# A change to a kernel

A Trainium2 kernel in raw Bass. Each change is traced through the code before it is run; then its result is given, and at the end why.

## The inputs

From the reference program:

~~~python
D_MODEL = 1024
BATCH = 1
SEQ = 256
DEPTH = 2
N_MOD = 6
EPS = 1e-6
SSM_EXPAND = 2
SSM_D_INNER = SSM_EXPAND * D_MODEL
SSM_HEAD_DIM = 64
SSM_HEADS = SSM_D_INNER // SSM_HEAD_DIM
SSM_GROUPS = 4
SSM_STATE = 128
SSM_CONV = 4
SSM_CHUNK = 128
SSM_CONV_DIM = SSM_D_INNER + 2 * SSM_GROUPS * SSM_STATE
ATT_HEAD_DIM = 64
ATT_KV_HEADS = D_MODEL // ATT_HEAD_DIM
ATT_PATTERNS = ((128, 1), (512, 4), (2048, 16))
ATT_GROUPS = len(ATT_PATTERNS)
ATT_Q_HEADS = ATT_GROUPS * ATT_KV_HEADS
ATT_WIDTH = ATT_KV_HEADS * ATT_HEAD_DIM
REL_BUCKETS = 32
REL_MAX_DIST = 2048
HY_SIZES = (SSM_D_INNER, SSM_CONV_DIM, SSM_HEADS, ATT_Q_HEADS * ATT_HEAD_DIM, ATT_WIDTH, ATT_WIDTH)
HY_SPLITS = tuple(int(v) for v in np.cumsum(HY_SIZES)[:-1])
HY_IN_DIM = sum(HY_SIZES)
HY_OUT_DIM = SSM_D_INNER + ATT_WIDTH
CONV_WIDTH = 31
FFN_HIDDEN = -(-8 * D_MODEL // (3 * 256)) * 256
N_EVEN = (DEPTH + 1) // 2
N_ODD = DEPTH // 2
GRID_W = 64
CTX_LEN = 256
N_MIXERS = 2
NORM_EPS = 1e-6
def setup_inputs(seed=0):
    out = dict(first_inputs(seed))
    for name, value in second_inputs(seed + 1).items():
        if name != "x":
            out[name + "_2"] = value
    return out
def setup_inputs(seed=0):
    import zlib
    import numpy as np
    out = dict(_drawn_inputs(seed))
    spreads = {}
    factors = {'hy_conv_b': 8.0,
     'hy_d_skip': 3.451,
     'hy_ssm_norm_g': 4.3,
     'rel_table': 8.0,
     'cv_b_pw1': 8.0,
     'cv_b_dw': 7.63,
     'cv_ln_g': 4.998,
     'cv_ln_b': 8.0,
     'cv_b_pw2': 8.0,
     'norm_g_2': 3.548,
     'rwkv_w1_2': 8.0,
     'rwkv_w2_2': 8.0,
     'rwkv_a0_2': 8.0,
     'rwkv_k_k_2': 3.28,
     'rwkv_k_a_2': 3.434,
     'rwkv_lnx_g_2': 7.622,
     'rwkv_lnx_b_2': 8.0,
     'mla_q_norm_g_2': 8.0,
     'mla_w_qb_2': 3.243,
     'mla_kv_norm_g_2': 8.0}
    for name, (base, spread) in spreads.items():
        noise = np.random.default_rng([zlib.crc32(name.encode()), seed]).standard_normal(out[name].shape)
        drawn = base * np.exp(spread * noise) if base else spread * noise
        out[name] = __import__('jax').numpy.asarray(drawn.astype(out[name].dtype))
    for name, factor in factors.items():
        out[name] = (out[name] * factor).astype(out[name].dtype)
    return out
~~~

## The kernel

This version passes the check below. Parts that the changes do not touch are left out, as marked.

~~~python
import math
from contextlib import ExitStack
import numpy as np
import concourse.bass as bass
from concourse import mybir
F32 = mybir.dt.float32
U8 = mybir.dt.uint8
I32 = mybir.dt.int32
ACT = mybir.ActivationFunctionType
ALU = mybir.AluOpType
AX = mybir.AxisListType.X
P = 128
D = 1024
T = 256
KT = D // P
RING = 4
SLOT = KT * 512
# ... lines 18 to 21 left out
HEADS = 32
ST_Z, ST_XS, ST_B, ST_C, ST_Q, ST_K, ST_V = 0, 16, 32, 36, 40, 64, 72
NY = 80
# ... lines 25 to 31 stand in the diff
              ("kvg", 2), ("rw", 9 * 9)]
PAR = {}
NPAR = 0
for _name, _n in _PAR_SIZES:
# ... lines 36 to 40 left out
FIRST = {}
NSLOTS = 0
for _name, _n in _SLOTS:
    FIRST[_name] = NSLOTS
# ... lines 45 to 51 left out
class Steps:
    def __init__(self, eng, sem, done=0):
        self.eng, self.sem, self.done, self.n = eng, sem, done, 0
    def __call__(self, ins):
        self.n += 1
        ins.then_inc(self.sem, 1)
        self.eng.wait_ge(self.sem, self.done + self.n)
# ... lines 59 to 62 left out
def wait_slot(k, eng, n, turn=0):
    eng.wait_ge(k.slot_landed[n % RING], turn * 16 + 16 * (n // RING + 1))
def load_ahead(k, sp, first, count):
    def one(n, turn):
        sp.wait_ge(k.slot_used, turn * RING + (n + 1))
        sp.dma_start(k.ring[:, n % RING, :], k.stream[turn * RING + (n + RING)]).then_inc(
            k.slot_landed[n % RING], 16)
    count = min(count, NSLOTS - RING - first)
    turns = count // RING
# ... lines 72 to 80 left out
def ring_tile(k, n, kt, col, width=P):
    return k.ring[:, n % RING, kt * 512 + col:kt * 512 + col + width]
def row(k, name, i=0, n=1):
    c = PAR[name] + i
# ... lines 85 to 112 stand in the diff
            load_ahead(k, sp, first, RING)
# ... lines 114 to 155 stand in the diff
    count = len(jobs)
    with ExitStack() as ctx:
# ... lines 158 to 160 left out
        summed = ctx.enter_context(nc.semaphore("norm_summed"))
        step = ctx.enter_context(nc.semaphore("norm_step"))
        rooted = ctx.enter_context(nc.semaphore("norm_rooted"))
        block = ctx.enter_context(nc.Block())
        half = nt // 2
        @block.scalar
        def _(act):
# ... lines 168 to 170 left out
            for n in range(count):
                act.wait_ge(step, n + 1)
                nc.scalar.activation(rstd[:, n, :], rstd[:, n, :], ACT.Sqrt).then_inc(rooted, 1)
            for n, (src, scale, bias, dst) in enumerate(jobs):
                if bias is not None:
                    act.wait_ge(step, count + 2 * n + 2)
# ... lines 177 to 208 left out
def stage_scales(nc, k, pairs):
    with ExitStack() as ctx:
        block = ctx.enter_context(nc.Block())
        @block.vector
        def _(dve):
            for out, sc, g in pairs:
                nc.vector.scalar_tensor_tensor(out, sc, 1.0, g, ALU.add, ALU.mult)
def slot_products(k, pe, n, turn, rhs, outs, kts=range(KT), start=True, stop=True, width=P):
    wait_slot(k, pe, n, turn)
    for i, out in enumerate(outs):
        for kt in kts:
# ... lines 220 to 251 stand in the diff
        def _(sp):
            sp.dma_start(wdt[:], a["wdt"]).then_inc(wdt_landed, 16)
            load_ahead(k, sp, first, 20)
        @block.gpsimd
        def _(pool):
            pool.dma_start(mod_w, a["mod_rest"][0]).then_inc(mod_landed, 16)
            def load(t, j):
                pool.wait_ge(mod_half, t * RING + (j + 1))
                pool.dma_start(mod_w, a["mod_rest"][t * RING + (j + 1)]).then_inc(mod_landed, 16)
# ... lines 261 to 263 left out
            for j in range(3 * RING, 4 * RING - 1):
                load(0, j)
# ... lines 266 to 272 stand in the diff
                    mm = pe.matmul(k.psum[7][:, c * HEADS:(c + 1) * HEADS], h[:, kt, c * P:(c + 1) * P],
                                   wdt[:, kt, :], start=(kt == 0), stop=(kt == KT - 1))
            mm.then_inc(dt_done, 1)
            def one(t, j, t0, mod, conv):
                pe.wait_ge(stored_dve, t * RING + (RING * t0 + j + 1))
                pe.wait_ge(stored_act, t * RING + (RING * t0 + j + 1))
# ... lines 279 to 293 stand in the diff
            dve.wait_ge(dt_done, 1)
# ... lines 295 to 319 stand in the diff
                dve.wait_ge(stored_dve, t * 2 + (2 + 4 + p // 2 + 1))
                done = 6 * p
                for tap in range(4):
                    for e in range(2):
                        i = t * (2 * RING) + (2 * p + e)
                        src = y[:, bass.ds(i + ST_XS, 1), :]
                        dst = acc[:, e:e + 1, :]
                        def w(c):
                            return k.par[:, bass.ds(i * 5 + (PAR["conv"] + c), 1)]
                        if tap == 0:
                            dve.wait_ge(conv_stored, t * (2 * RING) + (2 * p + e + 1))
                            ins = nc.vector.tensor_scalar(dst, src, w(3), w(4), ALU.mult, ALU.add)
                        else:
                            ins = nc.vector.scalar_tensor_tensor(
                                dst[:, :, tap:], src[:, :, :T - tap], w(3 - tap), dst[:, :, tap:], ALU.mult, ALU.add)
                        ins.then_inc(conv_summed if tap == 3 else conv_step, 1)
                    if tap < 3:
                        done += 2
                        dve.wait_ge(conv_step, t * (6 * RING) + done)
            def one(t, j, t0, mod, conv):
# ... lines 340 to 344 left out
                dve.wait_ge(k.slot_used, t * RING + (first + n + 1))
                nc.vector.tensor_copy(y[:, bass.ds(t * 16 + 4 * n, 2), :],
                                      k.psum[2 * (j % 2)][:]).then_inc(stored_dve, 1)
            over_phases(dve, one)
# ... lines 349 to 355 stand in the diff
                if conv:
                    p = RING * (t0 - 2) + j
                    for e in range(2):
                        act.wait_ge(conv_summed, t * (2 * RING) + (2 * p + e + 1))
                        nc.scalar.activation(y[:, bass.ds(t * (2 * RING) + (2 * p + e + ST_XS), 1), :],
                                             acc[:, e:e + 1, :], ACT.Silu).then_inc(conv_stored, 1)
# ... lines 362 to 371 stand in the diff
                for q in range(4):
                    nc.scalar.activation(y[:, 4 * q:4 * q + 4, :], y[:, 4 * q:4 * q + 4, :], ACT.Silu)
            over_phases(act, one, gates)
DT, DA, ACS, TOTAL, DT_END = range(5)
def stage_dt(nc, k, a, dtok, hd):
    with ExitStack() as ctx:
        hrow = ctx.enter_context(nc.sbuf_tensor("headrow", [P, 2, HEADS], F32))
        w = ctx.enter_context(nc.sbuf_tensor("dt_work", [P, 8, 2 * HEADS], F32))
        landed = ctx.enter_context(nc.semaphore("headrow_landed"))
        step = ctx.enter_context(nc.semaphore("dt_step"))
        done = ctx.enter_context(nc.semaphore("dt_act"))
        summed = ctx.enter_context(nc.semaphore("dt_summed"))
        dt_ready = ctx.enter_context(nc.semaphore("dt_ready"))
        block = ctx.enter_context(nc.Block())
# ... lines 386 to 391 left out
        def _(sp):
            sp.dma_start(hrow[:], a["headrow"].rearrange("p (r h) -> p r h", r=2)).then_inc(landed, 16)
# ... lines 394 to 404 left out
        def _(pe):
            pe.wait_ge(step, 11)
            pe.matmul(k.psum[0][:, 0:64], const(k, "tri"), hd[:, DA, :], start=True, stop=True)
            pe.matmul(k.psum[1][:, 0:64], const(k, "ones"), hd[:, DA, :], start=True, stop=True).then_inc(summed, 1)
# ... lines 409 to 440 left out
        def sem(name):
            return ctx.enter_context(nc.semaphore("ssd_" + name))
# ... lines 443 to 458 left out
        block = ctx.enter_context(nc.Block())
# ... lines 460 to 573 left out
        block = ctx.enter_context(nc.Block())
        @block.vector
        def _(dve):
            for lo, hi in ((0, 4), (4, 8), (8, 12), (12, 16)):
                nc.vector.tensor_tensor(y[:, ST_XS + lo:ST_XS + hi, :], y[:, ST_XS + lo:ST_XS + hi, :],
                                        y[:, lo:hi, :], ALU.mult)
# ... lines 580 to 587 left out
        landed = ctx.enter_context(nc.semaphore("bias_landed"))
# ... lines 589 to 591 left out
        block = ctx.enter_context(nc.Block())
        @block.sync
        def _(sp):
            sp.dma_start(rel[:], a["rel_table"]).then_inc(landed, 16)
            sp.dma_start(onehot[:], a["bias_onehot"]).then_inc(landed, 16)
            sp.dma_start(neg[:], a["bias_neg"]).then_inc(landed, 16)
            sp.wait_ge(masked, 1)
            sp.dma_start(table, flat[:]).then_inc(kept, 16)
            sp.wait_ge(kept, 16)
        @block.tensor
        def _(pe):
            pe.wait_ge(landed, 48)
            pe.matmul(k.psum[0][0:48, 0:384], rel[:], onehot[:], start=True, stop=True).then_inc(looked_up, 1)
        @block.vector
        def _(dve):
            dve.wait_ge(looked_up, 1)
            nc.vector.tensor_tensor(flat[:], k.psum[0][0:48, 0:384], neg[:], ALU.add).then_inc(masked, 1)
# ... lines 609 to 615 left out
        def sem(name):
            return ctx.enter_context(nc.semaphore("att_" + name))
        half = sb("half", [P, 6])
# ... lines 619 to 621 left out
        bias = y[:, 0:12, :].rearrange("p (u e g) v -> p u e g v", u=2, e=2)
# ... lines 623 to 632 left out
        step = sem("step")
# ... lines 634 to 638 left out
            def _(sp):
                sp.dma_start(half[:], a["half_masks"]).then_inc(half_landed, 16)
                sp.wait_ge(half_landed, 16)
        block = ctx.enter_context(nc.Block())
# ... lines 643 to 801 left out
def stage_out(nc, k, first, rhs, gain):
    groups = 2
    per = -(-len(rhs) // KT)
    with ExitStack() as ctx:
        done = ctx.enter_context(nc.semaphore("out_done"))
        block = ctx.enter_context(nc.Block())
        @block.sync
        def _(sp):
            load_ahead(k, sp, first, groups * per)
        @block.tensor
        def _(pe):
            n = first
            for grp in range(groups):
                for part in range(per):
# ... lines 816 to 822 left out
                    mm.then_inc(k.slot_used, 1)
                    n += 1
        @block.vector
        def _(dve):
            for grp in range(groups):
                dve.wait_ge(k.slot_used, first + (grp + 1) * per)
                for i in range(4):
# ... lines 830 to 836 stand in the diff
    with ExitStack() as lay:
        hid = lay.enter_context(nc.sbuf_tensor(f"ffn_hidden{which}", [P, FT, T], F32))
        with ExitStack() as ctx:
            gate = ctx.enter_context(nc.sbuf_tensor(f"ffn_gate{which}", [P, 2, 512], F32))
# ... lines 841 to 861 stand in the diff
                for n in range(2):
                    pool.dma_start(mod_w[:, n, :], mods[n]).then_inc(mod_landed[n], 16)
                def load(j, t):
                    pool.wait_ge(mod_summed, t * RING + (j + 1))
                    pool.dma_start(mod_w[:, j % 2, :], mods[t * RING + (j + 2)]).then_inc(mod_landed[j % 2], 16)
# ... lines 867 to 869 left out
                for j in range(turns * RING, NM - 2):
                    load(j, 0)
# ... lines 872 to 935 stand in the diff
                    if j >= turns * RING:
                        mod(j + 1, 0)
                    dve.wait_ge(gated, t * RING + (j + 1))
                    nc.vector.tensor_tensor(hid[:, bass.ds(t * 8 + 2 * j, 2), :].rearrange("p a t -> p (a t)"),
# ... lines 940 to 943 left out
def stage_conformer(nc, k, a, h):
# ... lines 945 to 947 left out
    with ExitStack() as lay:
# ... lines 949 to 951 left out
        first = FIRST["pw1"]
        with ExitStack() as ctx:
            sig = sq
            diag = ctx.enter_context(nc.sbuf_tensor("cv_diag", [P, len(ON_PE), TAPS, P], F32))
            sigmoid = ctx.enter_context(nc.semaphore("cv_sigmoid"))
# ... lines 957 to 960 left out
            step = ctx.enter_context(nc.semaphore("cv_step"))
# ... lines 962 to 964 left out
            def _(sp):
                load_ahead(k, sp, first, NS)
                sp.dma_start(k.ctx[:], a["ctxt"]).then_inc(ctx_landed, 16)
                sp.wait_ge(ctx_landed, 16)
            @block.gpsimd
            def _(pool):
                nc.gpsimd.memset(u[:, :, 0:PAD], 0.0).then_inc(padded, 1)
                for n, i in enumerate(ON_PE):
                    nc.gpsimd.tensor_tensor(
                        diag[:, n, :, :], const(k, "ident").unsqueeze(1).to_broadcast([P, TAPS, P]),
                        row(k, "dw", i * (TAPS + 1), TAPS).unsqueeze(2).to_broadcast([P, TAPS, P]),
                        ALU.mult).then_inc(diag_made, 1)
# ... lines 977 to 1080 left out
        first = FIRST["pw2"]
        with ExitStack() as ctx:
            biased = ctx.enter_context(nc.semaphore("cv_biased"))
            block = ctx.enter_context(nc.Block())
            @block.sync
            def _(sp):
                load_ahead(k, sp, first, 2)
            @block.tensor
            def _(pe):
                rhs = [u[:, kt, PAD:] for kt in range(KT)]
                for j in range(2):
                    outs = [k.psum[4 * j + i][:, 0:T] for i in range(4)]
                    slot_products(k, pe, first + j, 0, rhs, outs).then_inc(k.slot_used, 1)
            @block.scalar
            def _(act):
                for m in range(KT):
                    act.wait_ge(k.slot_used, first + m // 4 + 1)
                    nc.scalar.activation(v[:, m, :], k.psum[m][:, 0:T], ACT.Identity,
                                         bias=row(k, "pw2b", m)).then_inc(biased, 1)
            @block.vector
            def _(dve):
                for m in range(KT):
                    dve.wait_ge(biased, m + 1)
                    nc.vector.scalar_tensor_tensor(k.x[:, m, :], v[:, m, :], k.mod[:, 64 + m:65 + m], k.x[:, m, :],
                                                   ALU.mult, ALU.add)
GN_EPS = 64e-5
CH = 128
# ... lines 1108 to 1115 stand in the diff
        step = ctx.enter_context(nc.semaphore("shift_step"))
        block = ctx.enter_context(nc.Block())
        @block.sync
        def _(sp):
            sp.dma_start(w1[:], a["lora_in"]).then_inc(k.w1_landed, 16)
        @block.vector
        def _(dve):
            s = Steps(dve, step)
            s(nc.vector.tensor_scalar(xs, hs, -1.0, None, ALU.mult))
            s(nc.vector.scalar_tensor_tensor(xs[:, :, 1:], hs[:, :, :T - 1], 0.5, xs[:, :, 1:], ALU.mult, ALU.add))
            s(nc.vector.scalar_tensor_tensor(xs[:, :, :T - 1], hs[:, :, 1:], 0.5, xs[:, :, :T - 1], ALU.mult,
                                             ALU.add))
def stage_rwkv_in(nc, k, h, xx, w1, lora, kept):
    R, K, V, G, W, A = range(6)
    first = FIRST["rkvg"]
# ... lines 1131 to 1140 left out
        block = ctx.enter_context(nc.Block())
        order = [(W, l0), (A, l1), (R, l0), (K, l1), (V, l0), (G, xx)]
        @block.sync
        def _(sp):
            load_ahead(k, sp, first, 4)
# ... lines 1146 to 1208 left out
        self.sem, self.n, self.seen = sem, 0, {}
# ... lines 1210 to 1264 left out
    k, rest = item[0], item[1:]
# ... lines 1266 to 1304 left out
def stage_rwkv_scan(nc, k, a, lora, kept, o):
    HALF_E = -math.exp(-0.5)
    with ExitStack() as ctx:
# ... lines 1308 to 1320 left out
        def sem(name):
            return ctx.enter_context(nc.semaphore("rw_" + name))
        MT, AKT, RBT, RKT = (in_ring(2, 2, NCH, P) for _ in range(4))
# ... lines 1324 to 1334 left out
        hs_, eh, dec = sb("half", NCH), sb("eh", NCH), sb("dec", 4)
# ... lines 1336 to 1344 left out
        HALVES = [slice(0, 64), slice(64, 128)]
# ... lines 1346 to 1377 left out
        def run(items, turns, part):
            with ExitStack() as inner:
# ... lines 1380 to 1617 left out
                def _(dve):
# ... lines 1619 to 1626 left out
                    def body(t):
# ... lines 1628 to 1631 left out
                        for i, item in enumerate(items):
# ... lines 1633 to 1790 left out
                            elif kind == "read5":
                                do(i, v.tensor_tensor(yf[:], yf[:], bonv[:], ALU.add), "ysum")
                                dst = o[:, bass.ds(t, 1), :] if turns else o[:, KT:KT + 1, :]
# ... lines 1794 to 1804 left out
def stage_rwkv_out(nc, k, o):
    first = FIRST["rwout"]
    with ExitStack() as ctx:
        block = ctx.enter_context(nc.Block())
        @block.sync
        def _(sp):
            for n in range(first, first + RING):
                sp.dma_start(k.ring[:, n % RING, :], k.stream[n]).then_inc(k.slot_landed[n % RING], 16)
            load_ahead(k, sp, first, 2)
        @block.tensor
        def _(pe):
            rhs = [o[:, 1 + kt, :] for kt in range(KT)]
            for j in range(2):
                slot_products(k, pe, first + j, 0, rhs, [k.psum[4 * j + i][:] for i in range(4)]).then_inc(
                    k.slot_used, 1)
        @block.vector
        def _(dve):
            for m in range(KT):
                dve.wait_ge(k.slot_used, first + m // 4 + 1)
                for dst, cols, c in ((k.ctx, slice(0, T), True), (k.x, slice(T, 2 * T), False)):
# ... lines 1825 to 1831 stand in the diff
    with ExitStack() as lay:
        lora = lay.enter_context(nc.sbuf_tensor("lora", [P, 2, 2, 512], F32))
# ... lines 1834 to 1846 left out
def stage_mla_in(nc, k, a, h, rope, qc, kvc, kpe, gate):
    first = FIRST["mlain"]
    X = slice(T, 2 * T)
    with ExitStack() as ctx:
        turned = ctx.enter_context(nc.sbuf_tensor("kpe_turned", [P, T], F32))
        act_evac = ctx.enter_context(nc.semaphore("mlain_act_evac"))
        step = ctx.enter_context(nc.semaphore("mlain_step"))
        b = k.psum
        block = ctx.enter_context(nc.Block())
        @block.sync
        def _(sp):
            load_ahead(k, sp, first, 4)
# ... lines 1859 to 1894 left out
        def _(dve):
            s = Steps(dve, step)
            dve.wait_ge(k.slot_used, first + 2)
            nc.vector.tensor_copy(kpe[:, 0:T], b[2][:, 0:T])
            nc.vector.tensor_tensor(kpe[:, X], b[2][:, X], rope[:, 0, :], ALU.mult)
            s(nc.vector.tensor_tensor(turned[:], b[5][:, X], rope[:, 1, :], ALU.mult))
            nc.vector.tensor_tensor(kpe[:, X], kpe[:, X], turned[:], ALU.add)
def stage_mla_up(nc, k, rope, qc, kvc, kn, v, qn, qp):
    first = FIRST["mlab"]
    with ExitStack() as ctx:
        turned = ctx.enter_context(nc.sbuf_tensor("qp_turned", [P, 4, T], F32))
        act_evac = ctx.enter_context(nc.semaphore("mlaup_act"))
        dve_evac = ctx.enter_context(nc.semaphore("mlaup_dve"))
        done = ctx.enter_context(nc.semaphore("mlaup_pe"))
        b = k.psum
        block = ctx.enter_context(nc.Block())
        @block.sync
        def _(sp):
            load_ahead(k, sp, first, 3)
# ... lines 1914 to 1949 left out
        def _(act):
            for m in range(8):
                act.wait_ge(done, m + 1)
                nc.scalar.copy(kn[:, m, :], b[m][:]).then_inc(act_evac, 1)
            act.wait_ge(k.slot_used, first + 2)
            for i in range(4):
                nc.scalar.copy(qn[:, 2 * i:2 * i + 2, :].rearrange("p i t -> p (i t)"), b[i][:])
# ... lines 1957 to 1977 left out
        def sem(name):
            return ctx.enter_context(nc.semaphore("mla_" + name))
# ... lines 1980 to 1989 left out
        turned, p_down, o_up, o_down, step = (sem(n) for n in ("turned", "p_down", "o_up", "o_down", "step"))
        TURNED0, P_DOWN0, EXPED0, O_UP0, O_DOWN0 = 4, 2, 4, U, 2
        ident = const(k, "ident")
        block = ctx.enter_context(nc.Block())
# ... lines 1994 to 2089 left out
def stage_mla(nc, k, a):
    with ExitStack() as lay:
        def sb(name, shape):
            return lay.enter_context(nc.sbuf_tensor("mla_" + name, shape, F32))
        rope, half = sb("rope", [P, 2, T]), sb("half", [P, 6])
        qc, kvc, kpe, gate = sb("qc", [P, 3, T]), sb("kvc", [P, 2, 512]), sb("kpe", [P, 512]), sb("gate", [P, KT, T])
        with nc.semaphore("mla_consts") as landed, nc.Block() as block:
            @block.sync
            def _(sp):
                sp.dma_start(rope[:], a["rope"].rearrange("p (i t) -> p i t", i=2)).then_inc(landed, 16)
                sp.dma_start(half[:], a["half_masks"]).then_inc(landed, 16)
                sp.wait_ge(landed, 32)
# ... lines 2102 to 2112 left out
def build(nc, a, out):
    with ExitStack() as top:
        k = Core()
        k.stream = a["stream"]
# ... lines 2117 to 2123 stand in the diff
        k.next_mod = top.enter_context(nc.sbuf_tensor("next_mod", [P, 2, 48], F32))
        k.gain = top.enter_context(nc.sbuf_tensor("gain", [P, 32], F32))
        k.psum = [top.enter_context(nc.psum_tensor(f"bank{b}", [P, 512], F32)) for b in range(8)]
        k.slot_landed = [top.enter_context(nc.semaphore(f"slot_landed{s}")) for s in range(RING)]
        k.slot_used = top.enter_context(nc.semaphore("slot_used"))
        k.x_landed = top.enter_context(nc.semaphore("x_landed"))
        k.w1_landed = top.enter_context(nc.semaphore("lora_in_landed"))
        k.by_pool = {n: top.enter_context(nc.semaphore(n)) for n in (
# ... lines 2132 to 2138 stand in the diff
        stage_store(nc, k, out)
def stage_clear(nc, k):
    with nc.Block() as block:
        @block.sync
        def _(sp):
            sp.sem_clear(range(k.first_stage_sem, 256))
def stage_store(nc, k, out):
    with nc.semaphore("out_stored") as stored, nc.Block() as block:
        @block.sync
        def _(sp):
            sp.dma_start(out, k.x[:]).then_inc(stored, 16)
            sp.wait_ge(stored, 16)
# ... lines 2151 to 2178 stand in the diff
            stage_ssd(nc, k, y, hd)
        stage_ssm_gate(nc, k, y)
# ... lines 2181 to 2185 left out
def _slots(w, groups=None):
    kk, n = w.shape
    kslots, nslots = -(-kk // D), -(-n // 512)
    full = np.zeros((kslots * D, nslots * 512), w.dtype)
    full[:kk, :n] = w
    return full.reshape(kslots, KT, P, nslots, 512).transpose(3, 0, 2, 1, 4).reshape(-1, P, SLOT)
def _pairs(a, b, width=256):
    n = a.shape[1] // width
    both = np.stack([a.reshape(D, n, width), b.reshape(D, n, width)], 2)
    return both.reshape(D, 2 * a.shape[1])
def _one_slot(parts):
    flat = np.concatenate([p.reshape(P, -1) for p in parts], 1)
# ... lines 2198 to 2205 stand in the diff
    w = i["hy_w_in"][0]
    s[1] = _slots(np.concatenate([w[:, :DI + CONV_DIM], w[:, DI + CONV_DIM + HEADS:]], 1))
    s += [_slots(i["rwkv_w_in_2"][0][j]) for j in range(4)] + [_slots(i["rwkv_w_out_2"][0])]
# ... lines 2209 to 2220 left out
    stream = np.concatenate(s, 0)
    assert stream.shape == (NSLOTS, P, SLOT), (stream.shape, NSLOTS)
    return stream
def _rows(*vectors):
    return np.concatenate([v.reshape(-1, P).T for v in vectors], 1)
def lay_par(i):
    conv = np.stack([*i["hy_conv_w"][0], i["hy_conv_b"][0]], 0)
    dw = np.stack([*i["cv_w_dw"][0], i["cv_b_dw"][0]], 0)
    rw = np.stack([i["rwkv_w0_2"][0, 0], i["rwkv_w0_2"][0, 1], i["rwkv_a0_2"][0, 0], i["rwkv_a0_2"][0, 1],
                   i["rwkv_k_k_2"][0], i["rwkv_k_a_2"][0], i["rwkv_r_k_2"][0].reshape(-1),
# ... lines 2231 to 2237 stand in the diff
                i["norm_g_2"][0], i["norm_g_2"][1], i["rwkv_mu_2"][0], i["final_g_2"], i["mla_q_norm_g_2"][0],
                i["mla_kv_norm_g_2"][0], tilewise(rw), np.zeros((9 * P,), rw.dtype))
    assert par.shape == (P, NPAR), (par.shape, NPAR)
# ... lines 2241 to 2272 left out
def lay_inputs(i):
    def tokens(x):
        return _cols(np.ascontiguousarray(x.reshape(T, D).T))
# ... lines 2276 to 2284 stand in the diff
    out["headrow"] = np.concatenate([np.broadcast_to(i["hy_dt_bias"][0], (P, HEADS)),
                                     np.broadcast_to(i["hy_a_log"][0], (P, HEADS))], 1)
# ... lines 2287 to 2304 left out
~~~

## The check

Each version is built for the chip and then run in the instruction-level simulator with its race detector on. The run must end, and the outputs must be finite and agree with the reference within bounds. A version can fail by a data race, a semaphore race, a deadlock, NaN or inf, wrong values, a read of memory that it has not written, or a refusal by the build. The simulator fills memory that was never written with NaN and refuses most reads of bytes that still belong to an earlier tile. The race detector takes semaphore waits and drains, with what follows from them, as order. Queue order serves between TensorE's matmuls and transposes, except in the row-tile case below; on another engine it does not order a compute instruction's write after an earlier compute instruction's read, whatever the distance. It also counts as data races, when nothing orders them, two engines on one PSUM bank and 32-partition quadrant, reads included; two matmuls from different row tiles of one tiling mode into one bank and quadrant; and two Pool instructions in which different Q7 cores both read or both write the same 16 partitions, the cores being counted from each operand's start partition. A wait on an engine's compute instruction covers its earlier compute instructions. Most reads of SBUF or PSUM bytes last written under another tensor's name are refused, padding included.

## Change 1, to the kernel above

~~~diff
--- before.py
+++ after.py
@@ -25,7 +25,7 @@
 FFN = 2816
 FT = FFN // P
 TAPS = 31
-_PAR_SIZES = [("c", 8), ("c2", 8), ("cctx", 8), ("adab0", 48), ("adab1", 48), ("modb0", 24), ("modb1", 24),
+_PAR_SIZES = [("adab0", 48), ("adab1", 48), ("modb0", 24), ("modb1", 24),
               ("nmix0", 8), ("nmix1", 8), ("nffn0", 8), ("nffn1", 8), ("final1", 8),
               ("conv", 24 * 5), ("dskip", 16), ("ssmg", 16), ("pw1b", 16), ("dw", 8 * 32), ("lng", 8),
               ("lnb", 8), ("pw2b", 8), ("norm2_0", 8), ("norm2_1", 8), ("mu", 48), ("final2", 8), ("qg", 3),
@@ -85,28 +85,28 @@
     return k.par[:, c:c + n]
 def const(k, name):
     return k.con[:, CON[name]:CON[name] + P]
-def stage_setup(nc, k, a):
+def stage_setup(nc, k, a, cvec):
     with ExitStack() as ctx:
         landed = ctx.enter_context(nc.semaphore("setup_landed"))
         silu_done = ctx.enter_context(nc.semaphore("setup_silu"))
         block = ctx.enter_context(nc.Block())
         @block.sync
         def _(sp):
+            sp.dma_start(cvec, a["cvec"][:, 0:D].to_broadcast([P, D])).then_inc(landed, 16)
+            for n in range(RING):
+                sp.dma_start(k.ring[:, n, :], k.stream[n]).then_inc(k.slot_landed[n], 16)
             sp.dma_start(k.par[:], a["par"]).then_inc(landed, 16)
             sp.dma_start(k.con[:], a["con"]).then_inc(landed, 16)
-            for n in range(RING):
-                sp.dma_start(k.ring[:, n, :], k.stream[n]).then_inc(k.slot_landed[n], 16)
             sp.dma_start(k.x[:], a["xt"]).then_inc(k.x_landed, 16)
-            sp.wait_ge(landed, 32)
+            sp.wait_ge(landed, 48)
         @block.scalar
         def _(act):
-            act.wait_ge(landed, 32)
-            nc.scalar.activation(k.cs[:], row(k, "c", 0, 24), ACT.Silu).then_inc(silu_done, 1)
+            act.wait_ge(landed, 48)
+            nc.scalar.activation(cvec, cvec, ACT.Silu).then_inc(silu_done, 1)
+def mod_tile(nc, products, w, vec, out, bias):
+    return nc.vector.tensor_tensor_reduce(products, w, vec, 1.0, bias, ALU.mult, ALU.add, out)
 def stage_mod(nc, k, first, vec, out, bias):
     with ExitStack() as ctx:
-        part = ctx.enter_context(nc.sbuf_tensor(f"mod_part{first}", [P, RING, 512], F32))
-        summed = ctx.enter_context(nc.semaphore("mod_summed"))
-        step = ctx.enter_context(nc.semaphore("mod_step"))
         block = ctx.enter_context(nc.Block())
         @block.sync
         def _(sp):
@@ -114,42 +114,14 @@
             sp.wait_ge(k.x_landed, 16)
         @block.vector
         def _(dve):
-            s = Steps(dve, step)
             for j in range(RING):
                 wait_slot(k, dve, first + j)
                 w = k.ring[:, (first + j) % RING, :]
-                for kt in range(KT):
-                    acc = part[:, j, :]
-                    if kt == 0:
-                        s(nc.vector.tensor_scalar(acc, w[:, 0:512], vec[:, 0:1], None, ALU.mult))
-                    else:
-                        ins = nc.vector.scalar_tensor_tensor(
-                            acc, w[:, kt * 512:kt * 512 + 512], vec[:, kt:kt + 1], acc, ALU.mult, ALU.add)
-                        if kt < KT - 1:
-                            s(ins)
-                        else:
-                            ins.then_inc(summed, 1)
-            dve.wait_ge(k.slot_used, first + RING)
-            nc.vector.tensor_tensor(out, k.psum[0][:, 0:4 * RING], bias, ALU.add)
-        @block.tensor
-        def _(pe):
-            for j in range(RING):
-                pe.wait_ge(summed, j + 1)
                 for q in range(4):
-                    mm = pe.matmul(k.psum[0][:, j * 4 + q:j * 4 + q + 1], part[:, j, q * P:(q + 1) * P],
-                                   const(k, "ones")[:, 0:1], start=True, stop=True)
-                mm.then_inc(k.slot_used, 1)
-def stage_mod_bias(nc, k, out, bias):
-    with nc.Block() as block:
-        @block.vector
-        def _(dve):
-            for v, dst in enumerate(out):
-                nc.vector.tensor_tensor(dst, k.next_mod[:, v, :], bias, ALU.add)
-def stage_mod_rest(nc, k):
-    with nc.Block() as block:
-        @block.vector
-        def _(dve):
-            nc.vector.tensor_tensor(k.mod[:, 16:48], k.mod[:, 16:48], row(k, "adab0", 16, 32), ALU.add)
+                    c = 4 * j + q
+                    wt = w[:, q * D:(q + 1) * D]
+                    ins = mod_tile(nc, wt, wt, vec, out[:, c:c + 1], bias[:, c:c + 1])
+                ins.then_inc(k.slot_used, 1)
 def stage_norm(nc, k, src, nt, width, scale, bias, dst, name):
     stage_norms(nc, k, [(src, scale, bias, dst)], nt, width, name)
 def stage_norms(nc, k, jobs, nt, width, name):
@@ -220,32 +192,26 @@
             mm = pe.matmul(out, ring_tile(k, n, kt, i * P), rhs[kt], start=start and kt == kts[0],
                            stop=stop and kt == kts[-1])
     return mm
-def stage_hyin(nc, k, h, y, a, dtok):
+def stage_hyin(nc, k, h, y, a, dtok, vec):
     first = FIRST["hyin"]
     mod_w = k.ctx[:].rearrange("p i t -> p (i t)")
-    vec = k.cs[:, 0:8]
     PHASES = ((0, 2, True, False), (2, 2, True, True), (4, 1, False, True))
     with ExitStack() as ctx:
         wdt = ctx.enter_context(nc.sbuf_tensor("hyin_wdt", [P, KT, HEADS], F32))
-        part = ctx.enter_context(nc.sbuf_tensor("hyin_mod_part", [P, 2, 512], F32))
         acc = ctx.enter_context(nc.sbuf_tensor("conv_acc", [P, 2, T], F32))
         def sem(name):
             return ctx.enter_context(nc.semaphore(name))
         wdt_landed, stored_dve, stored_act, dt_done = (sem(n) for n in ("wdt_landed", "hyin_stored_dve",
                                                                         "hyin_stored_act", "hyin_dt"))
         mod_landed = k.by_pool["hyin_mod_landed"]
-        mod_half, mod_step, mod_up, mod_stored = (sem("hmod_" + n) for n in ("half", "step", "up", "stored"))
+        mod_half = sem("hmod_half")
         conv_step, conv_summed, conv_stored = (sem(n) for n in ("conv_step", "conv_summed", "conv_stored"))
         block = ctx.enter_context(nc.Block())
         def over_phases(eng, one, between=None):
             for t0, turns, mod, conv in PHASES:
-                if turns > 1:
-                    with eng.Fori(0, turns) as t:
-                        for j in range(RING):
-                            one(t, j, t0, mod, conv)
-                else:
+                for t in range(turns):
                     for j in range(RING):
-                        one(0, j, t0, mod, conv)
+                        one(t, j, t0, mod, conv)
                 if between is not None and t0 == 0:
                     between()
         @block.sync
@@ -266,7 +232,6 @@
         @block.tensor
         def _(pe):
             rhs = [h[:, kt, :] for kt in range(KT)]
-            pe.sem_inc(mod_up, 2)
             pe.wait_ge(wdt_landed, 16)
             for c in range(2):
                 for kt in range(KT):
@@ -279,15 +244,6 @@
                 b = 2 * (j % 2)
                 outs = [k.psum[b + i // 2][:, (i % 2) * T:(i % 2 + 1) * T] for i in range(4)]
                 slot_products(k, pe, first + RING * t0 + j, t, rhs, outs).then_inc(k.slot_used, 1)
-                if mod and j % 2 == 1:
-                    pe.wait_ge(mod_half, t * RING + (RING * t0 + j + 1))
-                    if j == 1:
-                        pe.wait_ge(mod_stored, t + (t0 + 1))
-                    for q in range(4):
-                        mm = pe.matmul(k.psum[4][:, (j // 2) * 4 + q:(j // 2) * 4 + q + 1],
-                                       part[:, j // 2, q * P:(q + 1) * P], const(k, "ones")[:, 0:1],
-                                       start=True, stop=True)
-                    mm.then_inc(mod_up, 1)
             over_phases(pe, one)
         @block.vector
         def _(dve):
@@ -295,25 +251,13 @@
             nc.vector.tensor_copy(dtok[:], k.psum[7][:, 0:2 * HEADS])
             dve.sem_inc(stored_dve, 2)
             def half_slot(t, j, t0):
-                n = RING * t0 + j
-                dve.wait_ge(mod_landed, t * (16 * RING) + 16 * (n + 1))
-                acc_m = part[:, j // 2, :]
-                if j % 2 == 0:
-                    dve.wait_ge(mod_up, t * 2 + (n // 2 + 1))
-                else:
-                    dve.wait_ge(mod_half, t * RING + n)
-                s = Steps(dve, mod_step, t * (3 * RING) + 3 * n)
-                for q in range(4):
-                    kt = 4 * (j % 2) + q
-                    w = mod_w[:, q * 512:(q + 1) * 512]
-                    if kt == 0:
-                        ins = nc.vector.tensor_scalar(acc_m, w, vec[:, 0:1], None, ALU.mult)
-                    else:
-                        ins = nc.vector.scalar_tensor_tensor(acc_m, w, vec[:, kt:kt + 1], acc_m, ALU.mult, ALU.add)
-                    if q < 3:
-                        s(ins)
-                    else:
-                        ins.then_inc(mod_half, 1)
+                n = RING * (t + t0) + j
+                dve.wait_ge(mod_landed, 16 * (n + 1))
+                for q in range(2):
+                    c = 16 + 2 * n + q
+                    wt = mod_w[:, q * D:(q + 1) * D]
+                    ins = mod_tile(nc, wt, wt, vec, k.mod[:, c:c + 1], row(k, "adab0", c))
+                ins.then_inc(mod_half, 1)
             def convolve(t, j, t0):
                 p = RING * (t0 - 2) + j
                 dve.wait_ge(stored_act, t * 2 + (2 + 4 + p // 2 + 1))
@@ -349,7 +293,6 @@
         @block.scalar
         def _(act):
             act.sem_inc(stored_act, 2)
-            act.sem_inc(mod_stored, 1)
             act.sem_inc(conv_stored, 2)
             def one(t, j, t0, mod, conv):
                 n = RING * t0 + j
@@ -362,10 +305,6 @@
                 act.wait_ge(k.slot_used, t * RING + (first + n + 1))
                 nc.scalar.copy(y[:, bass.ds(t * 16 + 4 * n + 2, 2), :],
                                k.psum[2 * (j % 2) + 1][:]).then_inc(stored_act, 1)
-                if mod and j == RING - 1:
-                    act.wait_ge(mod_up, t * 2 + (2 * t0 + 4))
-                    nc.scalar.copy(k.mod[:, bass.ds(t * 8 + (16 + 8 * t0), 8)],
-                                   k.psum[4][:, 0:8]).then_inc(mod_stored, 1)
             def gates():
                 act.wait_ge(stored_dve, 2 + 8)
                 act.wait_ge(stored_act, 2 + 8)
@@ -830,7 +769,7 @@
                     m = grp * 4 + i
                     nc.vector.scalar_tensor_tensor(k.x[:, m, :], k.psum[m][:, 0:T], gain[:, m:m + 1], k.x[:, m, :],
                                                    ALU.mult, ALU.add)
-def stage_ffn(nc, k, h, up, down, gain, which, mods, vectors):
+def stage_ffn(nc, k, h, up, down, gain, which, mods, cvec, vectors, bias):
     count = FT // 2
     turns = count // RING
     NM, nv = 12, len(vectors)
@@ -841,21 +780,24 @@
             gated = ctx.enter_context(nc.semaphore("ffn_gated"))
             stored = ctx.enter_context(nc.semaphore("ffn_stored"))
             mod_w = ctx.enter_context(nc.sbuf_tensor(f"next_w{which}", [P, 2, SLOT], F32))
-            part = ctx.enter_context(nc.sbuf_tensor(f"next_part{which}", [P, 2, nv, 512], F32))
             mod_landed = [k.by_pool[f"ffn{which}_{i}_landed"] for i in ("even", "odd")]
             mod_summed = ctx.enter_context(nc.semaphore("mod_summed"))
-            mod_step = ctx.enter_context(nc.semaphore("mod_step"))
-            mod_up = ctx.enter_context(nc.semaphore("mod_up"))
-            mod_stored = ctx.enter_context(nc.semaphore("mod_stored"))
+            vec = ctx.enter_context(nc.sbuf_tensor(f"next_vec{which}", [P, nv, D], F32))
+            if nv > 1:
+                junk = ctx.enter_context(nc.sbuf_tensor(f"next_products{which}", [P, SLOT], F32))
+            vec_landed = ctx.enter_context(nc.semaphore("next_vec_landed"))
+            vec_ready = ctx.enter_context(nc.semaphore("next_vec_ready"))
             block = ctx.enter_context(nc.Block())
             def over_slots(eng, one):
-                with eng.Fori(0, turns) as t:
+                for t in range(turns):
                     for j in range(RING):
                         one(j, t)
                 for j in range(turns * RING, count):
                     one(j, 0)
             @block.sync
             def _(sp):
+                sp.dma_start(vec[:].rearrange("p v n -> p (v n)"), cvec.to_broadcast([P, nv * D])).then_inc(
+                    vec_landed, 16)
                 load_ahead(k, sp, up, count)
             @block.gpsimd
             def _(pool):
@@ -872,64 +814,37 @@
             @block.tensor
             def _(pe):
                 rhs = [h[:, kt, :] for kt in range(KT)]
-                pe.sem_inc(mod_up, 2)
-                def mod(j, t):
-                    pe.wait_ge(mod_summed, t * RING + (j + 1))
-                    if j % RING == 0:
-                        pe.wait_ge(mod_stored, t * nv + nv * (j // RING + 1))
-                    for v in range(nv):
-                        for q in range(4):
-                            c = (j % RING) * 4 + q
-                            mm = pe.matmul(k.psum[4 + v][:, c:c + 1], part[:, j % 2, v, q * P:(q + 1) * P],
-                                           const(k, "ones")[:, 0:1], start=True, stop=True)
-                    mm.then_inc(mod_up, 1)
                 def one(j, t):
                     pe.wait_ge(stored, t * RING + (j + 1))
                     b = 2 * (j % 2)
                     outs = [k.psum[b + i // 2][:, (i % 2) * T:(i % 2 + 1) * T] for i in range(4)]
                     slot_products(k, pe, up + j, t, rhs, outs).then_inc(k.slot_used, 1)
-                    mod(j, t)
                 over_slots(pe, one)
-                mod(NM - 1, 0)
             @block.scalar
             def _(act):
-                act.sem_inc(mod_stored, nv)
+                act.wait_ge(vec_landed, 16)
+                nc.scalar.activation(vec[:], vec[:], ACT.Silu).then_inc(vec_ready, 1)
                 def one(j, t):
                     act.wait_ge(k.slot_used, t * RING + (up + j + 1))
                     act.wait_ge(stored, t * RING + (j + 1))
                     nc.scalar.activation(gate[:, j % 2, :], k.psum[2 * (j % 2)][:], ACT.Silu).then_inc(gated, 1)
-                    if j == RING - 1:
-                        store(j, t)
-                def store(j, t):
-                    act.wait_ge(mod_up, t * RING + (j + 3))
-                    for v in range(nv):
-                        nc.scalar.copy(k.next_mod[:, v, bass.ds(t * 16 + (j - 3) * 4, 16)],
-                                       k.psum[4 + v][:, 0:16]).then_inc(mod_stored, 1)
                 over_slots(act, one)
-                store(NM - 1, 0)
             @block.vector
             def _(dve):
                 dve.sem_inc(stored, 2)
+                dve.wait_ge(vec_ready, 1)
                 def mod(j, t):
-                    dve.wait_ge(mod_landed[j % 2], t * 32 + 16 * (j // 2 + 1))
-                    dve.wait_ge(mod_up, t * RING + (j + 1))
-                    s = Steps(dve, mod_step, t * (RING * (KT - 1) * nv) + j * (KT - 1) * nv)
-                    w = mod_w[:, j % 2, :]
-                    for kt in range(KT):
-                        for v, vec in enumerate(vectors):
-                            acc = part[:, j % 2, v, :]
-                            if kt == 0:
-                                ins = nc.vector.tensor_scalar(acc, w[:, 0:512], vec[:, 0:1], None, ALU.mult)
-                            else:
-                                ins = nc.vector.scalar_tensor_tensor(
-                                    acc, w[:, kt * 512:kt * 512 + 512], vec[:, kt:kt + 1], acc, ALU.mult, ALU.add)
-                            if kt < KT - 1:
-                                ins.then_inc(mod_step, 1)
-                                s.n += 1
-                            elif v == nv - 1:
-                                ins.then_inc(mod_summed, 1)
-                        if kt < KT - 1:
-                            dve.wait_ge(mod_step, s.done + s.n)
+                    n = t * RING + j
+                    dve.wait_ge(mod_landed[j % 2], 16 * (n // 2 + 1))
+                    if n and nv > 1:
+                        dve.wait_ge(mod_summed, n)
+                    for q in range(4):
+                        c = 4 * n + q
+                        wt = mod_w[:, j % 2, q * D:(q + 1) * D]
+                        for v, dst in enumerate(vectors):
+                            ins = mod_tile(nc, wt if v == nv - 1 else junk[:, q * D:(q + 1) * D], wt, vec[:, v, :],
+                                           dst[:, c:c + 1], bias[:, c:c + 1])
+                    ins.then_inc(mod_summed, 1)
                 def one(j, t):
                     if j <= turns * RING:
                         mod(j, t)
@@ -1108,8 +1023,8 @@
 NCH = 2 * T // CH
 SH, SC, GT = 0, 8, 16
 def mod2(k, layer, part, ctx=False):
-    c = 48 * ctx + 24 * layer + part
-    return k.mod[:, c:c + 8]
+    c = 24 * layer + part
+    return k.next_mod[:, int(ctx), c:c + 8]
 def stage_shift(nc, k, a, h, xx, w1):
     hs, xs = (b[:].rearrange("p k (s t) -> p (k s) t", s=2) for b in (h, xx))
     with ExitStack() as ctx:
@@ -1825,7 +1740,6 @@
                     nc.vector.scalar_tensor_tensor(dst[:, m, :], k.psum[m][:, cols],
                                                    mod2(k, 0, GT, c)[:, m:m + 1], dst[:, m, :], ALU.mult, ALU.add)
 def second_block(nc, k, a):
-    stage_mod_bias(nc, k, [k.mod[:, 0:48], k.mod[:, 48:96]], row(k, "modb0", 0, 48))
     stage_scales(nc, k, [(k.gain[:, 8 * i:8 * i + 8], mod2(k, i // 2, SC, i % 2 == 1),
                           row(k, f"norm2_{i // 2}", 0, 8)) for i in range(4)])
     kept = nc.dram_tensor("rwkv_projections", (KT + 1, P, 4, 512), F32).ap()
@@ -2117,7 +2031,6 @@
         k.ring = top.enter_context(nc.sbuf_tensor("ring", [P, RING, SLOT], F32))
         k.par = top.enter_context(nc.sbuf_tensor("par", [P, NPAR], F32))
         k.con = top.enter_context(nc.sbuf_tensor("con", [P, NCON], F32))
-        k.cs = top.enter_context(nc.sbuf_tensor("cs", [P, 24], F32))
         k.x = top.enter_context(nc.sbuf_tensor("x", [P, KT, T], F32))
         k.ctx = top.enter_context(nc.sbuf_tensor("ctx", [P, KT, T], F32))
         k.mod = top.enter_context(nc.sbuf_tensor("mod", [P, 96], F32))
@@ -2132,7 +2045,6 @@
             "hyin_mod_landed", "ffn0_even_landed", "ffn0_odd_landed", "ffn1_even_landed", "ffn1_odd_landed",
             "proj_even_kept", "proj_odd_kept", "proj_spare_kept")}
         k.first_stage_sem = max(m.num for m in k.by_pool.values()) + 1
-        stage_setup(nc, k, a)
         first_block(nc, k, a)
         stage_clear(nc, k)
         second_block(nc, k, a)
@@ -2151,28 +2063,29 @@
 def first_block(nc, k, a):
     with ExitStack() as lay:
         h = lay.enter_context(nc.sbuf_tensor("h", [P, KT, T], F32))
-        stage_mod(nc, k, FIRST["mod0"], k.cs[:, 0:8], k.mod[:, 0:16], row(k, "adab0", 0, 16))
-        stage_scales(nc, k, [(k.gain[:, 0:8], k.mod[:, 8:16], row(k, "nmix0", 0, 8))])
-        stage_norm(nc, k, k.x[:], KT, T, k.gain[:, 0:8], k.mod[:, 0:8], h, "mix0")
-        stage_hybrid(nc, k, a, h)
+        with nc.sbuf_tensor("y", [P, NY, T], F32) as y:
+            vec = y[:, ST_V:ST_V + 4, :].rearrange("p i t -> p (i t)")
+            stage_setup(nc, k, a, vec)
+            stage_mod(nc, k, FIRST["mod0"], vec, k.mod[:, 0:16], row(k, "adab0", 0, 16))
+            stage_scales(nc, k, [(k.gain[:, 0:8], k.mod[:, 8:16], row(k, "nmix0", 0, 8))])
+            stage_norm(nc, k, k.x[:], KT, T, k.gain[:, 0:8], k.mod[:, 0:8], h, "mix0")
+            stage_hybrid(nc, k, a, h, y, vec)
         stage_scales(nc, k, [(k.gain[:, 8:16], k.mod[:, 32:40], row(k, "nffn0", 0, 8))])
         stage_norm(nc, k, k.x[:], KT, T, k.gain[:, 8:16], k.mod[:, 24:32], h, "ffn0")
-        stage_ffn(nc, k, h, FIRST["up0"], FIRST["down0"], k.mod[:, 40:48], 0, a["mod_stream"][0], [k.cs[:, 0:8]])
-        stage_mod_bias(nc, k, [k.mod[:, 48:96]], row(k, "adab1", 0, 48))
+        stage_ffn(nc, k, h, FIRST["up0"], FIRST["down0"], k.mod[:, 40:48], 0, a["mod_stream"][0], a["cvec"][:, 0:D], [k.mod[:, 48:96]],
+                  row(k, "adab1", 0, 48))
         stage_scales(nc, k, [(k.gain[:, 0:8], k.mod[:, 56:64], row(k, "nmix1", 0, 8)),
                              (k.gain[:, 8:16], k.mod[:, 80:88], row(k, "nffn1", 0, 8))])
         stage_norm(nc, k, k.x[:], KT, T, k.gain[:, 0:8], k.mod[:, 48:56], h, "mix1")
         stage_conformer(nc, k, a, h)
         stage_norm(nc, k, k.x[:], KT, T, k.gain[:, 8:16], k.mod[:, 72:80], h, "ffn1")
         stage_ffn(nc, k, h, FIRST["up1"], FIRST["down1"], k.mod[:, 88:96], 1, a["mod_stream"][1],
-                  [k.cs[:, 8:16], k.cs[:, 16:24]])
+                  a["cvec"][:, D:3 * D], [k.next_mod[:, 0, :], k.next_mod[:, 1, :]], row(k, "modb0", 0, 48))
         stage_norm(nc, k, k.x[:], KT, T, row(k, "final1", 0, 8), None, k.x, "final1")
-def stage_hybrid(nc, k, a, h):
+def stage_hybrid(nc, k, a, h, y, vec):
     with ExitStack() as lay:
-        y = lay.enter_context(nc.sbuf_tensor("y", [P, NY, T], F32))
         dtok = lay.enter_context(nc.sbuf_tensor("dtok", [P, 2 * HEADS], F32))
-        stage_hyin(nc, k, h, y, a, dtok)
-        stage_mod_rest(nc, k)
+        stage_hyin(nc, k, h, y, a, dtok, vec)
         with ExitStack() as inner:
             hd = inner.enter_context(nc.sbuf_tensor("headvals", [P, 8, 2 * HEADS], F32))
             stage_dt(nc, k, a, dtok, hd)
@@ -2198,8 +2111,11 @@
     out = np.zeros((1, P, SLOT), flat.dtype)
     out[0, :, :flat.shape[1]] = flat
     return out
+def _turned(w):
+    n = w.shape[1] // P
+    return w.T.reshape(n // 4, 4, P, D).transpose(0, 2, 1, 3).reshape(n // 4, P, SLOT)
 def lay_stream(i):
-    s = [_slots(i["ada_w"][0][:, :2 * D]), None, _slots(i["hy_w_out"][0]),
+    s = [_turned(i["ada_w"][0][:, :2 * D]), None, _slots(i["hy_w_out"][0]),
          _slots(_pairs(i["ffn_w_gate"][0], i["ffn_w_up"][0])), _slots(i["ffn_w_down"][0]),
          _slots(_pairs(*np.split(i["cv_w_pw1"][0], 2, 1))), _slots(i["cv_w_pw2"][0]),
          _slots(_pairs(i["ffn_w_gate"][1], i["ffn_w_up"][1])), _slots(i["ffn_w_down"][1])]
@@ -2231,7 +2147,7 @@
                    i["rwkv_lnx_g_2"][0], i["rwkv_lnx_b_2"][0]], 0)
     def tilewise(m):
         return m.reshape(m.shape[0], -1, P).transpose(1, 0, 2)
-    par = _rows(i["c"], i["c_2"], i["c_ctx_2"], i["ada_b"][0], i["ada_b"][1], i["mod_b_2"][0], i["mod_b_2"][1],
+    par = _rows(i["ada_b"][0], i["ada_b"][1], i["mod_b_2"][0], i["mod_b_2"][1],
                 i["norm_mix_g"][0], i["norm_mix_g"][1], i["norm_ffn_g"][0], i["norm_ffn_g"][1],
                 i["final_norm_g"], tilewise(conv), np.repeat(i["hy_d_skip"][0], 64), i["hy_ssm_norm_g"][0],
                 i["cv_b_pw1"][0], tilewise(dw), i["cv_ln_g"][0], i["cv_ln_b"][0], i["cv_b_pw2"][0],
@@ -2276,9 +2192,10 @@
     w = i["hy_w_in"][0]
     out = constants()
     out["stream"] = lay_stream(i)
-    rest = _slots(i["ada_w"][0][:, 2 * D:])
+    rest = _turned(i["ada_w"][0][:, 2 * D:])
     out["mod_rest"] = rest.reshape(-1, P, 2, SLOT // 2).transpose(0, 2, 1, 3).reshape(-1, P, SLOT // 2)
-    out["mod_stream"] = np.stack([_slots(i["ada_w"][1]), np.concatenate([_slots(m) for m in i["mod_w_2"]], 0)], 0)
+    out["mod_stream"] = np.stack([_turned(i["ada_w"][1]), np.concatenate([_turned(m) for m in i["mod_w_2"]], 0)], 0)
+    out["cvec"] = np.concatenate([i["c"].reshape(1, D), i["c_2"].reshape(1, D), i["c_ctx_2"].reshape(1, D)], 1)
     out["par"] = lay_par(i)
     out["xt"], out["ctxt"] = tokens(i["x"]), tokens(i["ctx_2"])
     out["wdt"] = _cols(w[:, DI + CONV_DIM:DI + CONV_DIM + HEADS])
~~~

### Trace

1. Hunks in order.
 - `_PAR_SIZES` and `lay_par` drop `c`, `c2`, `cctx`; `k.cs` goes.
 - `stage_setup` broadcasts `cvec` into an AP it is given and applies Silu in place.
 - `stage_mod` replaces the column products and the ones-matmul with `mod_tile`, a VectorE multiply-reduce; `slot_used` is now incremented by VectorE.
 - `stage_mod_bias` and `stage_mod_rest` go.
 - `stage_hyin` unrolls its turns, drops `part`, `mod_step`, `mod_up`, `mod_stored` and PSUM bank 4, and writes `k.mod` directly.
 - `stage_ffn` gets `vec`, a conditional `junk`, `vec_landed` and `vec_ready`, and drops PE and ACT modulation work.
 - `mod2` reads `k.next_mod`.
 - `first_block` allocates `y` early and places `vec` in rows 72..75.
 - `_turned` lays the modulation weights out by output row; `cvec` is a new input.

2. Setup. Does 48 match? On `landed` there are three DMAs: `cvec`, `par`, `con`, so 3*16 = 48. SP and ACT both wait for 48. ACT rewrites `cvec` in place after that; the bytes are under the name `y`. `stage_mod` is a later block, as it was for `k.cs`. This closes.

3. Layout. For a slot, `_turned` gives `w.T` reshaped to (n/4, 4, 128, 1024) and transposed to (n/4, 128, 4, 1024). Partition p, piece q holds weight column (4s+q)*128+p over all 1024 inputs. `w[:, q * D:(q + 1) * D]` times the broadcast vector, summed, is output column c = 4j+q. `_rows` places the bias of column c*128+p at the same spot. `mod_rest` splits a slot into pieces 0,1 and 2,3, so c = 16+2n+q: n=0 gives 16,17; n=7 gives 30,31; n=15 gives 46,47. All 48 columns are covered. `mod_stream[1]` has two 3D matrices, 24+24 columns, 12 slots, matching `modb0`+`modb1` and `mod2`'s `24 * layer + part`.

4. `stage_mod`. Product output overwrites `wt`, which the same instruction reads at the same positions. Pieces q=0..3 are disjoint, and the ring refill waits for `slot_used` >= n+1. The increment sits on q=3, and a wait on it covers q=0..2. Four increments remain, so later `first + n` counts hold.

5. hyin unrolling. Phase (0,2) gives t=0,1 and slots 0..7; (2,2) gives 8..15; (4,1) gives 16..19. `wait_slot` and the `bass.ds` expressions take plain numbers with unchanged values. `mod_landed` is awaited at 16*(n+1), n=15 giving 256, for sixteen DMAs. Pool's next load waits `mod_half` >= n+1, so overwriting `mod_w` is ordered against both VectorE reads and its product writes.

6. Is `vec` in y rows 72..75 overwritten while VectorE reads it? Slot 18 stores rows 72,73 (VectorE) and 74,75 (ACT). The last modulation read is at n=15. PE's slot 18 waits for `stored_dve` >= 19; with the initial 2 that is the seventeenth store, slot 16, later in VectorE's program than n=15. Both writers then wait for PE's `slot_used` on slot 18. Ordered by semaphores. Convolution rows stop at 39 and gates touch rows 0..15. Closed.

7. Space. `y` coming earlier adds 80 KiB only to stages before hyin. For ffn1: ring 64, x, ctx and h 24, hidden 22, gate 4, `mod_w` 32, `vec` 8, `junk` 16, par about 3 KiB, plus constants: about 175 KiB, well below the 208 KiB limit.

8. ffn loading and counts. Here n = t*4+j. Slots 0..7 come from the unrolled turns, j=8 runs slots 8 and 9, then 10 and 11. The waits are 16*(n//2+1): n=0 is 16, n=5 is 48, n=11 is 96, for six DMAs on each semaphore. Pool refills buffer j%2 after `mod_summed` >= n+1. `vec` is landed, activated by ACT and awaited through `vec_ready`. Dropping `mod_up` leaves no PSUM reader behind.

9. ffn0, nv=1. `v == nv - 1` always holds, so every product goes in place over its own `wt`, and no other instruction on the slot touches that piece. No hazard between pieces.

10. ffn1, nv=2. `dve.wait_ge(mod_summed, n)` orders slot n against slot n-1's `junk` writes. What lies between the two vectors inside one piece? For slot 0, q=0:
 - v=0: `mod_tile(nc, junk[:, 0:1024], wt, vec[:, 0, :], ...)` reads `mod_w[:, 0, 0:1024]`.
 - v=1: `mod_tile(nc, wt, wt, vec[:, 1, :], ...)` writes `mod_w[:, 0, 0:1024]`.
 
 The first carries no `then_inc`; the only increment is after all q, on the q=3, v=1 instruction. No wait or drain stands between the pair. Both run on VectorE.

11. Does queue order serve? The check says that on an engine other than TensorE it does not order a write after an earlier read, whatever the distance. The Trainium skill's VectorE page likewise warns that its DRAIN is not a data-visibility fence. The wait at the start of a slot concerns the preceding slot and cannot separate v=0 from v=1 of this slot. The same pair recurs for q=1..3, and for n=5 in buffer 1 and n=11 in the last slot: 48 unordered pairs.

12. Can some other wait fall between them? The loop body holds only the two `mod_tile` calls for a piece, so nothing in the left-out lines can enter it. In contrast, the removed code had both vectors read `w` and write separate `part` accumulators, with a `mod_step` wait after each pair.

13. Weighing. Layout, counts, capacity and the placement of `vec` hold on the printed lines. Exact operand support of the multiply-reduce is not settled by the Trainium skill, which leaves slight doubt about a build refusal. The unordered write over `wt` after the v=0 read exists on every schedule of ffn1. The forecast is a data race on `next_w1`; an in-order run would probably still give right numbers.

Verdict before the run: it fails with a data race (chance of passing: 12 in 100).

### Result

The version passed the check. It also gave the right result on a Trainium2 chip.

## Why change 1 passed

A near version failed with a data race:

~~~text
RaceCondition: Single-core race (core 0)
WRITE(y) without proper synchronization with prior op WRITE(y) which is DVE instruction #1, but this WRITE is only synchronized with DVE instructions through #0.
Prior Instruction I-93 : DVE TENSOR_TENSOR_REDUCE wait:S[slot_landed0]>=16 out=[dt.float32@y_set+19456:[[20480, 128], [1, 1024]], dt.float32@mod_set:[[96, 128], [1, 1]]] in=[dt.float32@ring_set:[[16384, 128], [1, 1024]], dt.float32@y_set+18432:[[20480, 128], [1, 1024]], dt.float32@par_set:[[790, 128], [1, 1]], 1] isa_opcode=174 verify=True op_name=TENSOR_TENSOR_REDUCE rd1_en=True subdim=0 shape=CustomDveShape.TTSS imm2=0.0 row=1 perf_max=0 stateful=False 
[cut]
~~~

From that version to this one (the hunks that bear on the fault; 3 others are left out):

~~~diff
--- before.py
+++ after.py
@@ -120,5 +120,6 @@
                 for q in range(4):
                     c = 4 * j + q
-                    ins = mod_tile(nc, junk, w[:, q * D:(q + 1) * D], vec, out[:, c:c + 1], bias[:, c:c + 1])
+                    wt = w[:, q * D:(q + 1) * D]
+                    ins = mod_tile(nc, wt, wt, vec, out[:, c:c + 1], bias[:, c:c + 1])
                 ins.then_inc(k.slot_used, 1)
 def stage_norm(nc, k, src, nt, width, scale, bias, dst, name):
@@ -255,6 +256,6 @@
                 for q in range(2):
                     c = 16 + 2 * n + q
-                    ins = mod_tile(nc, junk, mod_w[:, q * D:(q + 1) * D], vec, k.mod[:, c:c + 1],
-                                   row(k, "adab0", c))
+                    wt = mod_w[:, q * D:(q + 1) * D]
+                    ins = mod_tile(nc, wt, wt, vec, k.mod[:, c:c + 1], row(k, "adab0", c))
                 ins.then_inc(mod_half, 1)
             def convolve(t, j, t0):
@@ -783,5 +784,6 @@
             mod_summed = ctx.enter_context(nc.semaphore("mod_summed"))
             vec = ctx.enter_context(nc.sbuf_tensor(f"next_vec{which}", [P, nv, D], F32))
-            junk = ctx.enter_context(nc.sbuf_tensor(f"next_junk{which}", [P, D], F32))
+            if nv > 1:
+                junk = ctx.enter_context(nc.sbuf_tensor(f"next_products{which}", [P, SLOT], F32))
             vec_landed = ctx.enter_context(nc.semaphore("next_vec_landed"))
             vec_ready = ctx.enter_context(nc.semaphore("next_vec_ready"))
@@ -835,8 +837,11 @@
                     n = t * RING + j
                     dve.wait_ge(mod_landed[j % 2], 16 * (n // 2 + 1))
+                    if n and nv > 1:
+                        dve.wait_ge(mod_summed, n)
                     for q in range(4):
                         c = 4 * n + q
+                        wt = mod_w[:, j % 2, q * D:(q + 1) * D]
                         for v, dst in enumerate(vectors):
-                            ins = mod_tile(nc, junk[:], mod_w[:, j % 2, q * D:(q + 1) * D], vec[:, v, :],
+                            ins = mod_tile(nc, wt if v == nv - 1 else junk[:, q * D:(q + 1) * D], wt, vec[:, v, :],
                                            dst[:, c:c + 1], bias[:, c:c + 1])
                     ins.then_inc(mod_summed, 1)
@@ -2060,10 +2065,10 @@
         h = lay.enter_context(nc.sbuf_tensor("h", [P, KT, T], F32))
         with nc.sbuf_tensor("y", [P, NY, T], F32) as y:
-            vec, junk = (y[:, ST_V + i:ST_V + i + 4, :].rearrange("p i t -> p (i t)") for i in (0, 4))
+            vec = y[:, ST_V:ST_V + 4, :].rearrange("p i t -> p (i t)")
             stage_setup(nc, k, a, vec)
-            stage_mod(nc, k, FIRST["mod0"], vec, junk, k.mod[:, 0:16], row(k, "adab0", 0, 16))
+            stage_mod(nc, k, FIRST["mod0"], vec, k.mod[:, 0:16], row(k, "adab0", 0, 16))
             stage_scales(nc, k, [(k.gain[:, 0:8], k.mod[:, 8:16], row(k, "nmix0", 0, 8))])
             stage_norm(nc, k, k.x[:], KT, T, k.gain[:, 0:8], k.mod[:, 0:8], h, "mix0")
-            stage_hybrid(nc, k, a, h, y, vec, junk)
+            stage_hybrid(nc, k, a, h, y, vec)
         stage_scales(nc, k, [(k.gain[:, 8:16], k.mod[:, 32:40], row(k, "nffn0", 0, 8))])
         stage_norm(nc, k, k.x[:], KT, T, k.gain[:, 8:16], k.mod[:, 24:32], h, "ffn0")
~~~

The main risk is VectorE writing discarded products over bytes it wrote earlier, with no wait between. Here `stage_mod` and `stage_hyin` put products over their own `wt`, and the pieces `q * D:(q + 1) * D` are disjoint. `mod_w` in `stage_hyin` is reused only after `mod_half`, Pool's reload and `mod_landed`. In ffn1, `junk` has four pieces, and `dve.wait_ge(mod_summed, n)` orders slot n after slot n-1.

The near version sent every product of a stage to one 1024-column `junk`, in `y` for `stage_mod` and `stage_hyin` and in `next_junk` for the ffn. Its message names a prior write to `y` at 19456 = 76*256, the old `junk` rows, with `mod` offset 0 and `ring` offset 0: j=0, q=0. The later write is likely q=1. It is synchronized only through DVE #0, while the prior write is #1. The message supplies the rule: VectorE queue order does not order two writes.

One pair stays unwaited in ffn1: v=0 reads `wt`, then v=1 writes it. The simulator accepted it, although the check's text says queue order does not order a write after a read. A likely reason is that v=1 itself reads the same `wt`; no printed line confirms this. The chip result was right. The Trainium skill's VectorE page says the next op waits for the pipe to empty, but also that an op that is not held starts earlier, so the page does not settle what protects the earlier read.

The trace in hindsight. Step 11 went wrong not in its rule, "queue order does not order a write after an earlier read, whatever the distance", but in the report expected from it. It applied the check's sentence to a pair whose second instruction, `mod_tile(nc, wt, wt, ...)`, both reads and writes the same piece, and expected it to be reported, with only 12 in 100 left for a pass. The printed code shows this shared read, but not how the detector treats it, so that confidence was unjustified; the pass contradicts the forecast.

Step 11 also stretched the DRAIN warning: the skill's measured failures there are reads of stale data after a write, not writes after a read. Step 13 called the fault present on every schedule; the write is unordered on each, and only the forecast of a data race falls. Step 12 overstated the removed code slightly: its `mod_step` wait followed each pair only for `kt < KT - 1`, not the last one.

Step 10 rightly noted that the `mod_summed` wait orders the `junk` writes, but no step made repeated product writes the central risk. The counts hold: 48 on `landed`, 96 at n=11, 19 on `stored_dve`, 48 pairs.

To carry over. When a VectorE reduction must also emit a product tensor nobody reads, check every pair of writes to that scratch for disjoint bytes, a semaphore wait or a drain. Treat an instruction that rewrites the very piece it reads, after another read of it, as a separate and less certain case than two unordered writes.
